# A change to a kernel

A Trainium2 kernel in raw Bass. Each change is traced through the code before it is run; then its result is given, and at the end why.

## The inputs

From the reference program:

~~~python
D_MODEL = 1024
BATCH = 1
SEQ = 128
DEPTH = 1
DEC_BATCH = 1
DEC_SEQ = 512
PAST_LEN = 256
GRID_W = 64
RET_HEADS = 4
RET_KD = D_MODEL // 8
RET_VD = D_MODEL // 4
RET_CHUNK = 128
DIFF_HEADS = 8
DIFF_HD = D_MODEL // 16
Q_BLOCK = 128
ROPE_BASE = 10000.0
N_GROUPS = 4
EXPERTS_PER_GROUP = 8
N_EXPERTS = N_GROUPS * EXPERTS_PER_GROUP
EXPERT_TOP_K = 2
EXPERT_FF = D_MODEL // 4
NORM_EPS = 1e-6
RET_QK_W = RET_HEADS * RET_KD
RET_V_W = RET_HEADS * RET_VD
DIFF_QK_W = DIFF_HEADS * 2 * DIFF_HD
DIFF_V_W = DIFF_HEADS * 2 * DIFF_HD
IN_WIDTHS = (RET_QK_W, RET_QK_W, RET_V_W, RET_V_W, DIFF_QK_W, DIFF_QK_W, DIFF_V_W, D_MODEL, D_MODEL)
IN_SPLITS = tuple(sum(IN_WIDTHS[:i + 1]) for i in range(len(IN_WIDTHS) - 1))
IN_W = sum(IN_WIDTHS)
kernel_name = 'hybrid_retention_diffattn_hmoe_diffusion_step'
F32 = jnp.float32
~~~

The reference program's inputs, by name, type and shape:

~~~text
x_prompt: float32 [1, 128, 1024]
x_sample: float32 [1, 512, 1024]
cache_diff_k: float32 [1, 1, 256, 8, 2, 64]
cache_diff_v: float32 [1, 1, 256, 8, 128]
state_ret_fwd: float32 [1, 1, 4, 128, 256]
state_ret_bwd: float32 [1, 1, 4, 128, 256]
c: float32 [1, 1024]
c_ctx: float32 [1024]
w_ada: float32 [1, 1024, 6144]
b_ada: float32 [1, 6144]
norm1_g: float32 [1, 1024]
norm2_g: float32 [1, 1024]
w_in: float32 [1, 1024, 8192]
ret_decay_fwd: float32 [1, 4]
ret_decay_bwd: float32 [1, 4]
ret_norm_g: float32 [1, 1024]
diff_lambda_q1: float32 [1, 64]
diff_lambda_k1: float32 [1, 64]
diff_lambda_q2: float32 [1, 64]
diff_lambda_k2: float32 [1, 64]
diff_subln_g: float32 [1, 128]
w_ret_o: float32 [1, 1024, 1024]
w_diff_o: float32 [1, 1024, 1024]
w_o: float32 [1, 1024, 1024]
router_group_w: float32 [1, 1024, 4]
router_group_b: float32 [1, 4]
router_expert_w: float32 [1, 1024, 32]
router_expert_b: float32 [1, 32]
moe_w_gate: float32 [1, 32, 1024, 256]
moe_w_up: float32 [1, 32, 1024, 256]
moe_w_down: float32 [1, 32, 256, 1024]
final_norm_g: float32 [1024]
~~~

## The kernel

This version passes the check below. Parts that the changes do not touch are left out, as marked.

~~~python
from contextlib import ExitStack
import numpy as np
import concourse.bass as bass
from concourse import mybir
F32 = mybir.dt.float32
F32R = mybir.dt.float32r
I32 = mybir.dt.int32
U32 = mybir.dt.uint32
ALU = mybir.AluOpType
ACT = mybir.ActivationFunctionType
AXX = mybir.AxisListType.X
P = 128
D = 1024
KC = D // P
NT = 5
PT = NT - 1
N512 = 512
N256 = 256
RH, RK, RV = 4, 128, 256
AH, DH = 8, 64
CTX = 256
KEYS = 512 + CTX
GRP, EPG, NE, FF = 4, 8, 32, 256
BLK = 64
PAIRS = NE // 2
# ... lines 26 to 31 stand in the diff
    i = np.arange(P, dtype=np.float32)
    rel = i[None, :] - i[:, None]
    s = np.float32(RK ** -0.5)
# ... lines 35 to 51 left out
    at, off = 0, {}
    for k, v in parts.items():
        off[k] = (at, at + v.shape[1])
        at += v.shape[1]
    r = {}
    r["before"] = (i[:, None] < i[None, :]) * 1.0
# ... lines 58 to 68 stand in the diff
        roff[k] = (at, at + v.shape[1])
        at += v.shape[1]
    return np.ascontiguousarray(main, np.float32), off, np.ascontiguousarray(route, np.float32), roff
def build(nc, a, o, coff, roff, nconst, nroute):
    ctx = ExitStack()
    with ctx:
        sem_names = {}
        def sem(name):
            s = ctx.enter_context(nc.semaphore(name))
            sem_names[name] = s
            return s
        def sb(name, shape, dt=F32):
            return ctx.enter_context(nc.sbuf_tensor(name, shape, dt))
        KB = 256
        arena_base = -(-nc.sbuf_base // 32) * 32
        arena = sb("arena", [P, 198 * KB])
        def at(kb, n, kb_end=None):
            v = arena[:, int(kb * KB):int(kb * KB) + n]
            return v
        def split_at(name, kb, k, n, dt=F32R):
            return nc.alloc_sbuf_tensor_at(name, [P, k, n], dt, offset=arena_base + int(kb * 1024))
# ... lines 90 to 104 left out
        left = {}
# ... lines 106 to 134 left out
        x1 = tiles(0, NT, D)
        g1_rows = tiles(20, 2, D)
        merge_t = tiles(76, 2, N256)
        h2T = at(118, KC * NT * P).rearrange("p (k t) -> p k t", k=KC)
# ... lines 139 to 150 stand in the diff
        act_t, act_s = tiles(134, 2, FF), tiles(136, 2, FF)
        act_a, act_aT = tiles(194, 2, FF), [at(196 + i, 2 * P).rearrange("p (k n) -> p k n", k=2) for i in range(2)]
        g2_rows, fin_row = tiles(118, 2, D), at(126, D)
        fin_t = tiles(162, 2, D)
        y1, y2 = tiles(28, NT, D), tiles(48, NT, D)
        scr_at = [178]
        def scratch(n):
            v = at(scr_at[0], n)
            scr_at[0] += -(-n // 8) / 32
            return v
# ... lines 161 to 164 left out
        hot = scratch(2 * NT * NE).rearrange("p (k t n) -> p k t n", k=2, t=NT)
        e_max, e_idx = scratch(2 * NT).rearrange("p (k t) -> p k t", k=2), scratch(2 * NT).rearrange("p (k t) -> p k t", k=2)
        e_x, e_den = scratch(NT), scratch(NT)
        e_any = scratch(NT * NE).rearrange("p (t n) -> p t n", t=NT)
        rank_m = scratch(NT * NE).rearrange("p (t n) -> p t n", t=NT)
        prod = scratch(2 * NT * NE).rearrange("p (k t n) -> p k t n", k=2, t=NT)
        cnt_a, cnt_b, over_at = [scratch(NE) for _ in range(3)]
        pads = [scratch(NE + 16) for _ in range(3)]
        over, over_end = pads[0][:, 16:16 + NE], pads[1][:, 16:16 + NE]
        cmp9 = scratch(NE * 9).rearrange("p (e m) -> p e m", m=9)
# ... lines 175 to 193 stand in the diff
        neg_half = sb("neg_half", [P, 48])
        cols = sb("cols", [P, 25])
        modc = sb("modc", [P, 48, 2])
        mul1 = sb("mul1", [P, KC, 2])
# ... lines 198 to 209 left out
        B = lambda i: ps[:, i, :]
        psf = ps[:].rearrange("p b n -> p (b n)")
# ... lines 212 to 218 stand in the diff
                   dk1=4608, dv0=5120, dv1=5632, gr0=6144, gr1=6656, gd0=7168, gd1=7680)
        SECTIONS = ["rq", "rk", "rv0", "rv1", "dq0", "dk0", "dv0", "rg0", "rg1", "gr0", "gr1", "gd0", "gd1", "dq1", "dk1", "dv1",
# ... lines 221 to 290 left out
        for s, hh, half in (("rg0", 0, None), ("rg0", 1, None), ("rg1", 0, 0), ("rg1", 1, 1)):
# ... lines 292 to 357 left out
        def final_engine(n):
            kind, what = dense[n][0], dense[n][1]
# ... lines 360 to 407 left out
        ld_ada = [sem(f"ld_ada{i}") for i in range(KC)]
        ld_state, ld_ctx = sem("ld_state"), [sem("ld_ctx0"), sem("ld_ctx1")]
        act_set, dve_set, pool_set, pe_set = sem("act_set"), sem("dve_set"), sem("pool_set"), sem("pe_set")
        dve_chain, act_chain, pool_chain = sem("dve_chain"), sem("act_chain"), sem("pool_chain")
        ssq_ready, rstd_ready, xn_ready = sem("ssq_ready"), sem("rstd_ready"), sem("xn_ready")
        pe_ada, ada_rows, pe_modT, mod_cols = sem("pe_ada"), sem("ada_rows"), sem("pe_modT"), sem("mod_cols")
        pe_dense, freed_a, freed_d = sem("pe_dense"), sem("freed_a"), sem("freed_d")
        rope_done, gate_done, merged = sem("rope_done"), sem("gate_done"), sem("merged")
        pe_u, u_read, u_keys = sem("pe_u"), sem("u_read"), sem("u_keys")
        pe_rt, rt_read, q_scaled = sem("pe_rt"), sem("rt_read"), sem("q_scaled")
        pe_sc, sc_masked, pe_o, o_read = sem("pe_sc"), sem("sc_masked"), sem("pe_o"), sem("o_read")
        o_stats, o_rstd, o_normed = sem("o_stats"), sem("o_rstd"), sem("o_normed")
        pe_scores, max_ready, exp_done, mixed_ready = sem("pe_scores"), sem("max_ready"), sem("exp_done"), sem("mixed_ready")
        tanh_done = sem("tanh_done")
        w_rounded, w_split, x_rounded, x_split = sem("w_rounded"), sem("w_split"), sem("x_rounded"), sem("x_split")
        st_gate, ld_gr, ld_gd = [sem(f"st_gate{i}") for i in range(4)], [sem(f"ld_gr{i}") for i in range(4)], sem("ld_gd")
# ... lines 424 to 430 stand in the diff
            ("st_sq2", "pool2", "h2_ready", "pe_h2", "h2_read", "pe_logits"))
        route_d, route_a, pe_rank, pe_table, idx_ready = (sem(x) for x in
# ... lines 433 to 450 stand in the diff
            e, v = freed[n]
            eng.wait_ge(freed_a if e == "A" else freed_d, v)
        def free(ins, n):
            ins.then_inc(freed_a if freed[n][0] == "A" else freed_d, 1)
        @block.sync
        def _(sp):
# ... lines 457 to 459 left out
            for r0, v in ((0, a["c"][0]), (8, a["c_ctx"]), (16, a["norm1_g"][0]), (24, a["norm2_g"][0]),
                          (32, a["ret_norm_g"][0])):
                sp.dma_start(rows[r0:r0 + 8, :], vec(v)).then_inc(ld_small, 16)
# ... lines 463 to 490 left out
            def mod_out():
# ... lines 492 to 496 left out
                sp.wait_ge(pe_ada, 3 * KC)
                sp.dma_start(states_b[:, 3, :].rearrange("p (h e) -> p h e", h=RH),
                             a["state_ret_bwd"][0, 0].rearrange("h d e -> d h e")).then_inc(ld_state, 16)
                sp.wait_ge(st_mod, 16 * 8)
# ... lines 501 to 511 stand in the diff
                             state_out[:, i, :].rearrange("p (h e) -> p h e", h=RH)).then_inc(st_ret, 16)
            def keys_out(half):
# ... lines 514 to 520 left out
            def gate_out(n):
                _, s, t, hh = dense[n]
# ... lines 523 to 526 left out
            def load_gate(v):
                _, s, t, hh = dense[wr_items[v]]
# ... lines 529 to 536 left out
            def residual():
# ... lines 538 to 542 left out
                for t in range(NT):
                    src = a["x_prompt"][0] if t == PT else a["x_sample"][0][t * P:(t + 1) * P, :]
                    sp.dma_start(x1[:, t, :], src).then_inc(ld_x1, 16)
                for s in range(2):
# ... lines 547 to 555 stand in the diff
            for e in plan:
                if e[0] == "ada":
                    i = e[1] * KC + e[2]
# ... lines 559 to 564 left out
                elif e[0] == "ret_end":
# ... lines 566 to 572 stand in the diff
                    sp.dma_start(h2_dram[t * P:(t + 1) * P, :], h2[t % 2]).then_inc(st_h2[t % 2], 16)
# ... lines 574 to 580 left out
                elif e[0] == "dense":
# ... lines 582 to 606 left out
                        load_expert(3, 3)
# ... lines 608 to 615 stand in the diff
                    elif item == ("T4", "m", PT, 1):
                        sp.wait_ge(pe_dense, n + 1)
                        for i in range(2):
                            sp.dma_start(scale2[:, i, :], mod_dram[i, 4 * D:5 * D].partition_broadcast(P)).then_inc(ld_row2, 16)
                            sp.dma_start(shift2[:, i, :], mod_dram[i, 3 * D:4 * D].partition_broadcast(P)).then_inc(ld_row2, 16)
            sp.wait_ge(h2_ready, NT)
            load_expert(4, 4)
            sp.wait_ge(pe_logits, NT)
            load_gate_up(5, 5)
# ... lines 625 to 653 stand in the diff
            with sp.If(n_over > 0):
                with sp.Fori(0, OVER // 2) as j:
                    with sp.If(n_over > 2 * j):
                        sp.wait_ge(ov_free, j + 1)
# ... lines 658 to 681 stand in the diff
        @block.tensor
        def _(pe):
# ... lines 684 to 708 left out
            def dense_item(n):
# ... lines 710 to 713 left out
                if item[0] == "mm":
                    _, s, t, hh = item
# ... lines 716 to 721 left out
                    _, x_hi, x_lo = left[kind]
# ... lines 723 to 726 left out
                else:
                    _, what, t, half = item
# ... lines 729 to 742 left out
                    else:
                        if what == "h":
                            pe.wait_ge(xn_ready, t + 1)
                            buf = xn
                        elif what == "o":
                            pe.wait_ge(gate_done, gate_at[(f"rg{half}", t, 1)])
                            buf = ret
                        elif what == "od":
                            pe.wait_ge(od_scaled, 4 * (half + 1))
                            buf = od
                        else:
                            pe.wait_ge(merged, 3 * NT + t + 1)
                            buf = merge
# ... lines 756 to 759 left out
            def update(e):
                _, u, half, b = e
# ... lines 762 to 896 left out
            pe.wait_ge(route_d, 3)
            pe.matmul(B(3)[:, 0:NT * NE], R("before"), e_any.rearrange("p t n -> p (t n)"), start=True, stop=True)
# ... lines 899 to 905 stand in the diff
                    mm = pe.transpose(B(k // 4)[:, (k % 4) * P:(k % 4 + 1) * P], xg[:, slot, k * P:(k + 1) * P], ident)
                return mm
# ... lines 908 to 915 stand in the diff
                    mm = pe.transpose(B(4)[:, k * P:(k + 1) * P], act_a[:, slot, k * P:(k + 1) * P], ident)
                return mm
            def down(slot, e0):
# ... lines 919 to 924 left out
            def pair_gathered(p, par, turn):
                pe.wait_ge(ld_xg[par], 16 * turn + 16)
                pe.wait_ge(xt_read, p)
                gathered(par).then_inc(pe_xt, 1)
            def pair(p, par, slot, turn, wturn, first=False, last=False):
                for i in range(2):
                    pe.wait_ge(ld_gu[slot + i], 32 * wturn + 32)
# ... lines 932 to 974 left out
        def _(act):
            chain = [0]
            def link(ins):
                chain[0] += 1
                ins.then_inc(act_chain, 1)
                act.wait_ge(act_chain, chain[0])
# ... lines 981 to 1005 left out
            def dense_item(n):
                item = dense[n]
                src = B(n % 2)
                if item[0] == "T4":
                    if freed[n][0] != "A":
                        return
                    _, what, t, half = item
# ... lines 1013 to 1046 left out
                _, s, t, hh = item
# ... lines 1048 to 1074 left out
                dst = {"rq": rq, "rk": rk, "rv": rv, "dq": dq, "dk": dk, "dv": dv}[kind]
                c0 = N256 * hh + (N512 * int(s[2]) if kind == "rv" else 0)
# ... lines 1077 to 1084 stand in the diff
                if e[0] == "dense":
                    dense_item(e[1])
                elif e[0] == "split":
                    high_part(*e[1:])
                elif e[0] == "Q":
# ... lines 1090 to 1093 left out
                    act.activation(psf[:, 3 * N512:5 * N512], x1[:, t, :], ACT.Square, accum_out=ssq[:, t:t + 1]).then_inc(st_sq2, 1)
# ... lines 1095 to 1121 left out
                elif e[0] == "S":
# ... lines 1123 to 1128 left out
                    for c in range(2):
                        act.activation(probs[:, c, 0:n], score[c][:, 0:n], ACT.Exp, bias=neg_mx[:, s % 2, c:c + 1],
                                       scale=DH ** -0.5, accum_out=den[:, s % 2, c:c + 1]).then_inc(exp_done, 1)
# ... lines 1132 to 1184 left out
            act.wait_ge(st_y[0], 16 * PAIRS // 2)
            act.wait_ge(st_y[1], 16 * PAIRS // 2)
            with act.If(n_over > 0):
                with act.Fori(0, OVER // 2) as j:
                    with act.If(n_over > 2 * j):
                        act.wait_ge(ov_xt, j + 1)
                        for i in range(2):
                            ins = act.copy(xgT[0][:, 4 * i:4 * i + 4, :], B(i).rearrange("p (k n) -> p k n", k=4))
                        ins.then_inc(ov_xr, 1)
                        act.wait_ge(ov_gu, j + 1)
                        act.activation(act_t[:, 0, :], B(2)[:, 0:FF], ACT.Tanh, scale=0.5).then_inc(ov_tanh, 1)
# ... lines 1196 to 1215 stand in the diff
            def link(ins):
                chain[0] += 1
                ins.then_inc(dve_chain, 1)
                dve.wait_ge(dve_chain, chain[0])
# ... lines 1220 to 1255 left out
            def ada_rows_out(r):
# ... lines 1257 to 1261 left out
                dst = modc[:, 16 * r:16 * r + 16, :].rearrange("p (j m) s -> p m j s", m=4)
# ... lines 1263 to 1269 left out
            def dense_item(n):
                item = dense[n]
                src = B(n % 2)
                if item[0] == "T4":
                    if freed[n][0] != "D":
                        return
                    _, what, t, half = item
# ... lines 1277 to 1294 left out
                _, s, t, hh = item
                kind = s[:2]
                c0 = N512 * int(s[2]) if len(s) > 2 else 0
                if kind in ("dq", "dk") and t < PT and hh == 1:
# ... lines 1299 to 1306 left out
                    for i in range(4):
                        ins = dve.tensor_tensor(tmp[i], x[:, :, :, i // 2, :], cs[i % 2], ALU.mult)
                    link(ins)
                    dve.tensor_tensor(x[:, :, :, 0, :], tmp[0], tmp[3], ALU.subtract)
                    ins = dve.tensor_tensor(x[:, :, :, 1, :], tmp[1], tmp[2], ALU.add)
# ... lines 1312 to 1354 left out
            def low_part(what, t, half):
                dve.wait_ge(x_rounded, split_n[(what, t, half)])
# ... lines 1357 to 1359 left out
            def router_input(t):
                if t == 0:
                    dve.wait_ge(ld_route, 16 * 6)
                    dve.wait_ge(ld_row2, 16 * 4)
                    for i in range(2):
                        ins = dve.scalar_tensor_tensor(out=scale2[:, i, :], in0=scale2[:, i, :], scalar=1.0, in1=n2_row,
                                                       op0=ALU.add, op1=ALU.mult)
                    link(ins)
                i = 1 if t == PT else 0
                dve.wait_ge(pool2, t + 1)
# ... lines 1370 to 1378 stand in the diff
                    dense_item(e[1])
                elif e[0] == "split":
# ... lines 1381 to 1390 left out
                elif e[0] == "U":
                    _, u, half, b = e
# ... lines 1393 to 1402 left out
                    else:
                        for i in range(2):
# ... lines 1405 to 1408 left out
                            ins = dve.scalar_tensor_tensor(out=new[:, h * RV:(h + 1) * RV], in0=old[:, h * RV:(h + 1) * RV],
# ... lines 1410 to 1469 left out
            def ramp_row(ap, lead=NE):
                return ap.unsqueeze(1).to_broadcast([P, lead, ap.shape[1]])
            def over_last(ap, n):
                return ap.unsqueeze(2).to_broadcast([P, ap.shape[1], n])
            def ramp(name, lead):
                r = R(name)
                return r.unsqueeze(1).to_broadcast([P, lead, r.shape[1]])
# ... lines 1477 to 1523 left out
            def pick(dst, table):
                for k in range(2):
                    ins = dve.tensor_tensor(prod[:, k, :, :], hot[:, k, :, :], table, ALU.mult)
# ... lines 1527 to 1535 left out
            link(dve.tensor_tensor(ob_s, ob_s, ei, ALU.subtract))
            link(dve.scalar_tensor_tensor(out=ob_s, in0=ob_s, scalar=NE - 1.0, in1=has, op0=ALU.add, op1=ALU.mult))
# ... lines 1538 to 1566 stand in the diff
                if not first:
                    dve.wait_ge(st_y[par], 16 * turn)
# ... lines 1569 to 1575 stand in the diff
            with dve.Fori(1, PAIRS // 2) as i:
                for par in range(2):
                    pair(2 * i + par, par, i)
            n_over = dve.value_load(n_ov[0:1, 0:1], min_val=0, max_val=OVER)
            dve.wait_ge(st_y[0], 16 * PAIRS // 2)
            dve.wait_ge(st_y[1], 16 * PAIRS // 2)
            with dve.If(n_over > 0):
# ... lines 1583 to 1618 stand in the diff
            def link(ins):
                chain[0] += 1
                ins.then_inc(pool_chain, 1)
                pool.wait_ge(pool_chain, chain[0])
# ... lines 1623 to 1625 left out
            pool.tensor_tensor(rstd[:], msq[:], neg_half[:, 0:NT], ALU.pow).then_inc(rstd_ready, 1)
# ... lines 1627 to 1667 left out
            def inverse_root(t, done):
                link(pool.tensor_scalar(msq[:, t:t + 1], ssq[:, t:t + 1], 1.0 / D, EPS, ALU.mult, ALU.add))
                pool.tensor_tensor(rstd[:, t:t + 1], msq[:, t:t + 1], neg_half[:, 0:1], ALU.pow).then_inc(done, 1)
            for t in range(NT):
                pool.wait_ge(st_sq2, t + 1)
                inverse_root(t, pool2)
# ... lines 1674 to 1710 stand in the diff
        "router_group_w", "router_group_b", "router_expert_w", "router_expert_b", "moe_w_gate", "moe_w_up",
        "moe_w_down", "final_norm_g"]
# ... lines 1713 to 1726 left out
~~~

## The check

Each version is built for the chip and then run in the instruction-level simulator with its race detector on. The run must end, and the outputs must be finite and agree with the reference within bounds. A version can fail by a data race, a semaphore race, a deadlock, NaN or inf, wrong values, a read of memory that it has not written, or a refusal by the build. The simulator fills memory that was never written with NaN and refuses most reads of bytes that still belong to an earlier tile. The race detector takes semaphore waits and drains, with what follows from them, as order. Queue order serves between TensorE's matmuls and transposes, except in the row-tile case below; on another engine it does not order a compute instruction's write after an earlier compute instruction's read, whatever the distance. It also counts as data races, when nothing orders them, two engines on one PSUM bank and 32-partition quadrant, reads included; two matmuls from different row tiles of one tiling mode into one bank and quadrant; and two Pool instructions in which different Q7 cores both read or both write the same 16 partitions, the cores being counted from each operand's start partition. A wait on an engine's compute instruction covers its earlier compute instructions. Most reads of SBUF or PSUM bytes last written under another tensor's name are refused, padding included.

## Change 1, to the kernel above

~~~diff
--- before.py
+++ after.py
@@ -26,6 +26,7 @@
 OVER = 20
 SLOTS = (NE + OVER) * BLK
 NPAIR = (NE + OVER) // 2
+NOWHERE = 4096
 EPS = 1e-6
 BIG = 1e30
 def host_constants():
@@ -58,11 +59,11 @@
     r["ones"] = np.ones((P, P))
     r["ramp128"] = np.broadcast_to(i, (P, P))
     r["ramp32"] = np.broadcast_to(np.arange(32), (P, 32))
-    r["ramp26"] = np.broadcast_to(np.arange(NPAIR), (P, NPAIR))
     r["x64"] = np.broadcast_to(64 * np.arange(1, 10), (P, 9))
     r["x128"] = np.broadcast_to(128 * np.arange(1, NPAIR), (P, NPAIR - 1))
-    r["ramp20"] = np.broadcast_to(np.arange(OVER), (P, OVER))
-    r["token"] = np.arange(NT)[None, :] * P + i[:, None]
+    token = np.tile(np.arange(NT)[None, :] * P + i[:, None], (1, 2))
+    r["from_row"] = token - NOWHERE
+    r["to_row"] = token + np.repeat(np.arange(2) * NT * P, NT)[None, :] - NOWHERE
     route = np.concatenate([np.asarray(v, np.float32) for v in r.values()], 1)
     at, roff = 0, {}
     for k, v in r.items():
@@ -139,12 +140,13 @@
         scale2, shift2 = tiles(162, 2, D), tiles(170, 2, D)
         h2 = [at(158, D), at(80, D)]
         n2_row = h2[1]
+        rows_of = lambda v: v.rearrange("p (k q) -> p q k", k=KC)
         assert nroute <= 2 * KB
         route = at(78, nroute)
         R = lambda k: route[:, roff[k][0]:roff[k][1]]
         rw = at(84, KC * 36).rearrange("p (k n) -> p k n", k=KC)
         rb = at(85.25, 36)
-        w_gu = [at(k, KC * 2 * FF).rearrange("p (k g f) -> p k g f", k=KC, g=2) for k in (28, 52, 86, 138, 162, 118)]
+        w_gu = [at(k, KC * 2 * FF).rearrange("p (g k f) -> p g k f", k=KC, g=2) for k in (28, 52, 86, 138, 162, 118)]
         w_dn = [at(k, 2 * D).rearrange("p (k n) -> p k n", k=2) for k in (44, 68, 102, 110, 20, 154)]
         xg, xgT = tiles(178, 2, D), [at(186 + 4 * i, D).rearrange("p (k n) -> p k n", k=KC) for i in range(2)]
         y_out = tiles(76, 2, D)
@@ -175,19 +177,16 @@
         cmp_r = scratch(2 * NT * 9).rearrange("p (x m) -> p x m", m=9)
         rk_s, ob_s, qq, slot, pair_i, pos_i, has = [scratch(2 * NT) for _ in range(7)]
         cmp_p = scratch(2 * NT * (NPAIR - 1)).rearrange("p (x m) -> p x m", m=NPAIR - 1)
-        hot_kb = scr_at[0]
-        scratch(2 * NT * P)
-        hot_pos = split_at("hot_places", hot_kb, 2 * NT, P)
-        val_kb = scr_at[0]
-        scratch(2 * NT * NPAIR)
-        val_pair = split_at("tokens_by_pair", val_kb, 2 * NT, NPAIR)
+        hot_pos = scratch(2 * NT * P).rearrange("p (x n) -> p x n", n=P)
+        by_pair = scratch(2 * NT * 3 * NPAIR).rearrange("p (x v n) -> p x v n", v=3, n=NPAIR)
         own_pair = scratch(2 * NT * NPAIR).rearrange("p (x n) -> p x n", n=NPAIR)
-        ov_cmp = scratch(OVER * NE).rearrange("p (j e) -> p j e", j=OVER)
+        ov_cmp = hot_pos[:, 0:OVER * NE // P, :].rearrange("p x n -> p (x n)").rearrange("p (j e) -> p j e", j=OVER)
         ov_f, n_ov_f = scratch(OVER), scratch(1)
         assert scr_at[0] <= 198, scr_at[0]
         row_idx = sb("row_idx", [P, NPAIR], U32)
         idx_now = sb("idx_now", [P, 1], U32)
-        y_idx = sb("y_idx", [P, 2 * NT], U32)
+        to_idx, to_now = sb("to_idx", [P, NPAIR], U32), sb("to_now", [P, 1], U32)
+        w_slot = at(84, NPAIR)
         w_tok = sb("w_tok", [P, 2, NT])
         ov_exp, n_ov = sb("ov_exp", [P, OVER], I32), sb("n_ov", [P, 1], I32)
         ssq, msq, rstd = sb("ssq", [P, NT]), sb("msq", [P, NT]), sb("rstd", [P, NT])
@@ -212,7 +211,7 @@
         score = [psf[:, 2 * N512:2 * N512 + KEYS], psf[:, 2 * N512 + KEYS:2 * N512 + 2 * KEYS]]
         h2_dram = nc.dram_tensor("h2_rows", [NT * P, D], F32).ap()
         gates_dram = nc.dram_tensor("gates", [2, P, NT, D], F32).ap()
-        y_dram = nc.dram_tensor("y_rows", [SLOTS, D], F32).ap()
+        y_dram = nc.dram_tensor("y_rows", [2 * NT * P, D], F32).ap()
         mod_dram = nc.dram_tensor("mod_rows_dram", [2, 6 * D], F32).ap()
         w_in = a["w_in"][0]
         off = dict(rq=0, rk=512, rv0=1024, rv1=1536, rg0=2048, rg1=2560, dq0=3072, dq1=3584, dk0=4096,
@@ -424,7 +423,6 @@
         pe_at, at_read, pe_pv, pv_read = sem("pe_at"), sem("at_read"), sem("pe_pv"), sem("pv_read")
         od_scaled, x1_ready = sem("od_scaled"), sem("x1_ready")
         st_mod, st_ret, st_kv = sem("st_mod"), sem("st_ret"), [sem("st_kv0"), sem("st_kv1")]
-        st_fill = sem("st_fill")
         st_h2 = [sem("st_h2_0"), sem("st_h2_1")]
         ld_x1, ld_g1, ld_route, ld_row2 = sem("ld_x1"), sem("ld_g1"), sem("ld_route"), sem("ld_row2")
         st_sq2, pool2, h2_ready, pe_h2, h2_read, pe_logits = (sem(x) for x in
@@ -433,18 +431,18 @@
             ("route_d", "route_a", "pe_rank", "pe_table", "idx_ready"))
         ld_gu, ld_dn = [sem(f"ld_gu{i}") for i in range(6)], [sem(f"ld_dn{i}") for i in range(6)]
         ld_xg = [sem("ld_xg0"), sem("ld_xg1")]
-        ov_take = sem("ov_take")
         pe_xt, xt_read, pe_gu, gu_tanh, gu_act, pe_aT, aT_read, pe_dn, y_a, y_d = (sem(x) for x in
             ("pe_xt", "xt_read", "pe_gu", "gu_tanh", "gu_act", "pe_aT", "aT_read", "pe_dn", "y_a", "y_d"))
         gu_half = sem("gu_half")
         st_y = [sem("st_y0"), sem("st_y1")]
-        (ov_free, ov_idx, ov_x, ov_w, ov_xt, ov_xr, ov_gu, ov_tanh, ov_half, ov_act, ov_aT, ov_ar, ov_dn, ov_ya,
-         ov_yd, ov_st, ov_over) = (sem("ov_" + x) for x in ("free", "idx", "x", "w", "xt", "xr", "gu", "tanh", "half",
-                                   "act", "aT", "ar", "dn", "ya", "yd", "st", "over"))
+        (ov_free, ov_idx, ov_x, ov_w, ov_xt, ov_xr, ov_gu, ov_tanh, ov_half, ov_act, ov_aT, ov_ar, ov_dn, ov_y,
+         ov_st, ov_over) = (sem("ov_" + x) for x in ("free", "idx", "x", "w", "xt", "xr", "gu", "tanh", "half",
+                                   "act", "aT", "ar", "dn", "y", "st", "over"))
         ld_y = [sem(f"ld_y{t}") for t in range(NT)]
-        y_used, fin_sq, fin_rstd, fin_ready, ld_fin = (sem(x) for x in ("y_used", "fin_sq", "fin_rstd", "fin_ready", "ld_fin"))
-        y_scaled, y_sum, y_gated = sem("y_scaled"), sem("y_sum"), sem("y_gated")
-        st_fin = [sem("st_fin0"), sem("st_fin1")]
+        ov_take = sem("ov_take")
+        x2_ready, fin_sq, fin_rstd, fin_ready, ld_fin = (sem(x) for x in ("x2_ready", "fin_sq", "fin_rstd", "fin_ready", "ld_fin"))
+        fin_scaled = sem("fin_scaled")
+        st_fin = sem("st_fin")
         n_freed = {"A": count["A"], "D": count["D"]}
         block = ctx.enter_context(nc.Block())
         def wait_freed(eng, n):
@@ -501,11 +499,6 @@
                 sp.wait_ge(ada_rows, 3)
                 sp.dma_start(state_f.rearrange("p (h e) -> p h e", h=RH),
                              a["state_ret_fwd"][0, 0].rearrange("h d e -> d h e")).then_inc(ld_state, 16)
-            def fill_out():
-                for i in range(OVER * BLK // (NT * P)):
-                    r0 = NE * BLK + i * NT * P
-                    sp.dma_start(y_dram[r0:r0 + NT * P, :].rearrange("(p k) n -> p (k n)", k=NT),
-                                 left["h"][1][:].bitcast(F32).rearrange("p t n -> p (t n)")).then_inc(st_fill, 16)
             def state_out_dma(i):
                 sp.wait_ge(u_read, 2 * (3 + i) + 2)
                 sp.dma_start(o[("out_ret_f", "out_ret_b")[i]][0, 0].rearrange("h d e -> d h e"),
@@ -547,9 +540,9 @@
                     sp.dma_start(g1_rows[:, s, :], mod_dram[s, 2 * D:3 * D].partition_broadcast(P)).then_inc(ld_g1, 16)
             def load_gate_up(e, slot):
                 for g, w in enumerate((a["moe_w_gate"], a["moe_w_up"])):
-                    sp.dma_start(w_gu[slot][:, :, g, :], w[0, e].rearrange("(k p) f -> p k f", p=P)).then_inc(ld_gu[slot], 16)
+                    sp.dma_start(w_gu[slot][:, g, :, :], w[0, e].rearrange("(p k) f -> p k f", p=P)).then_inc(ld_gu[slot], 16)
             def load_down(e, slot):
-                sp.dma_start(w_dn[slot], a["moe_w_down"][0, e].rearrange("(k p) n -> p k n", p=P)).then_inc(ld_dn[slot], 16)
+                sp.dma_start(w_dn[slot], a["moe_w_down"][0, e].rearrange("(p k) n -> p k n", p=P)).then_inc(ld_dn[slot], 16)
             def load_expert(e, slot):
                 load_gate_up(e, slot)
                 load_down(e, slot)
@@ -566,7 +559,6 @@
                     sp.wait_ge(pe_rt, NT)
                     sp.wait_ge(u_keys, len(UPDATES))
                     load_ctx(0)
-                    fill_out()
                 elif e[0] == "N":
                     t = e[1]
                     sp.wait_ge(h2_ready, t + 1)
@@ -608,8 +600,8 @@
                     elif n == last_of["wd1"]:
                         sp.wait_ge(pe_dense, n + 1)
                         sp.dma_start(route, a["route"]).then_inc(ld_route, 16)
-                        sp.dma_start(rw[:, :, 0:GRP], a["router_group_w"][0].rearrange("(k p) n -> p k n", p=P)).then_inc(ld_route, 16)
-                        sp.dma_start(rw[:, :, GRP:36], a["router_expert_w"][0].rearrange("(k p) n -> p k n", p=P)).then_inc(ld_route, 16)
+                        sp.dma_start(rw[:, :, 0:GRP], a["router_group_w"][0].rearrange("(p k) n -> p k n", p=P)).then_inc(ld_route, 16)
+                        sp.dma_start(rw[:, :, GRP:36], a["router_expert_w"][0].rearrange("(p k) n -> p k n", p=P)).then_inc(ld_route, 16)
                         sp.dma_start(rb[:, 0:GRP], a["router_group_b"][0].partition_broadcast(P)).then_inc(ld_route, 16)
                         sp.dma_start(rb[:, GRP:36], a["router_expert_b"][0].partition_broadcast(P)).then_inc(ld_route, 16)
                         sp.dma_start(n2_row, a["norm2_g"][0].partition_broadcast(P)).then_inc(ld_route, 16)
@@ -625,29 +617,23 @@
             sp.wait_ge(st_h2[0], 16 * 3)
             sp.wait_ge(st_h2[1], 16 * 2)
             load_down(5, 5)
-            def pair_io(p, par, into=None):
-                if into:
-                    sp.wait_ge(pe_gu, p + 1)
-                    for i in range(2):
-                        load_gate_up(into[0] + i, into[1] + i)
-                    sp.wait_ge(pe_dn, p + 1)
-                    for i in range(2):
-                        load_down(into[0] + i, into[1] + i)
-                sp.wait_ge(y_a, p + 1)
-                sp.wait_ge(y_d, p + 1)
-                sp.dma_start(y_dram[bass.ds(p * P, P), :], y_out[:, par, :]).then_inc(st_y[par], 16)
-            pair_io(0, 0, (6, 0))
-            pair_io(1, 1, (8, 2))
-            pair_io(2, 0)
+            def next_weights(p, e, slot):
+                sp.wait_ge(pe_gu, p + 1)
+                for i in range(2):
+                    load_gate_up(e + i, slot + i)
+                sp.wait_ge(pe_dn, p + 1)
+                for i in range(2):
+                    load_down(e + i, slot + i)
+            next_weights(0, 6, 0)
+            next_weights(1, 8, 2)
+            sp.wait_ge(pe_dn, 3)
             for i in range(2):
                 sp.dma_start(g2_rows[:, i, :], mod_dram[i, 5 * D:6 * D].partition_broadcast(P)).then_inc(ld_fin, 16)
             sp.dma_start(fin_row, a["final_norm_g"].partition_broadcast(P)).then_inc(ld_fin, 16)
             with sp.Fori(0, (PAIRS - 6) // 2) as i:
-                pair_io(2 * i + 3, 1, (4 * i + 10, 0))
-                pair_io(2 * i + 4, 0, (4 * i + 12, 2))
-            pair_io(PAIRS - 3, 1, (NE - 2, 0))
-            pair_io(PAIRS - 2, 0)
-            pair_io(PAIRS - 1, 1)
+                next_weights(2 * i + 3, 4 * i + 10, 0)
+                next_weights(2 * i + 4, 4 * i + 12, 2)
+            next_weights(PAIRS - 3, NE - 2, 0)
             for par in range(2):
                 sp.wait_ge(st_y[par], 16 * PAIRS // 2)
             n_over = sp.value_load(n_ov[0:1, 0:1], min_val=0, max_val=OVER)
@@ -658,24 +644,22 @@
                         for i in range(2):
                             e = sp.value_load(ov_exp[0:1, bass.ds(2 * j + i, 1)], min_val=0, max_val=NE - 1)
                             for g, w in enumerate((a["moe_w_gate"], a["moe_w_up"])):
-                                sp.dma_start(w_gu[i][:, :, g, :], w[0, bass.ds(e, 1)].rearrange("o (k p) f -> p (o k) f", p=P)).then_inc(ov_w, 16)
-                            sp.dma_start(w_dn[i], a["moe_w_down"][0, bass.ds(e, 1)].rearrange("o (k p) n -> p (o k) n", p=P)).then_inc(ov_w, 16)
-                        sp.wait_ge(ov_ya, j + 1)
-                        sp.wait_ge(ov_yd, j + 1)
-                        sp.dma_start(y_dram[bass.ds((j + PAIRS) * P, P), :], y_out[:, 0, :]).then_inc(ov_st, 16)
+                                sp.dma_start(w_gu[i][:, g, :, :], w[0, bass.ds(e, 1)].rearrange("o (p k) f -> p (o k) f", p=P)).then_inc(ov_w, 16)
+                            sp.dma_start(w_dn[i], a["moe_w_down"][0, bass.ds(e, 1)].rearrange("o (p k) n -> p (o k) n", p=P)).then_inc(ov_w, 16)
                         sp.wait_ge(ov_st, 16 * j + 16)
                         sp.sem_inc(ov_free, 1)
                     with sp.Else():
                         sp.nop()
             with sp.Else():
                 sp.nop()
-            sp.sem_inc(ov_over, 1)
+            sp.wait_ge(ov_over, 1)
+            for t in range(NT):
+                sp.dma_start(y1[:, t, :], y_dram[t * P:(t + 1) * P, :]).then_inc(ld_y[t], 16)
             for t in range(NT):
                 sp.wait_ge(fin_ready, t + 1)
                 dst = o["out_p"][0] if t == PT else o["out_s"][0][t * P:(t + 1) * P, :]
-                sp.dma_start(dst, fin_t[:, t % 2, :]).then_inc(st_fin[t % 2], 16)
-            sp.wait_ge(st_fin[0], 16 * 3)
-            sp.wait_ge(st_fin[1], 16 * 2)
+                sp.dma_start(dst, y2[:, t, :]).then_inc(st_fin, 16)
+            sp.wait_ge(st_fin, 16 * NT)
             sp.wait_ge(st_ret, 16 * 2)
             sp.wait_ge(st_kv[0], 16 * 2)
             sp.wait_ge(st_kv[1], 16 * 2)
@@ -899,7 +883,12 @@
             pe.matmul(B(4)[:, 0:NT * NE], R("ones"), e_any.rearrange("p t n -> p (t n)"), start=True, stop=True).then_inc(pe_rank, 1)
             pe.wait_ge(route_d, 4)
             for x in range(2 * NT):
-                mm = pe.matmul(B(5)[:, 0:NPAIR], hot_pos[:, x, :], val_pair[:, x, :], start=(x == 0), stop=(x == 2 * NT - 1))
+                mm = pe.matmul(B(5)[:, 0:2 * NPAIR], hot_pos[:, x, :], by_pair[:, x, 0:2, :].rearrange("p v n -> p (v n)"),
+                               start=(x == 0), stop=(x == 2 * NT - 1))
+            mm.then_inc(pe_table, 1)
+            pe.wait_ge(route_d, 5)
+            for x in range(2 * NT):
+                mm = pe.matmul(B(7)[:, 0:NPAIR], hot_pos[:, x, :], by_pair[:, x, 2, :], start=(x == 0), stop=(x == 2 * NT - 1))
             mm.then_inc(pe_table, 1)
             def gathered(slot):
                 for k in range(KC):
@@ -908,8 +897,8 @@
             def gate_up(slot, e0, bank_at):
                 for k in range(KC):
                     for i in range(2):
-                        mm = pe.matmul(B(bank_at)[BLK * i:BLK * (i + 1), :], xgT[slot][:, k, BLK * i:BLK * (i + 1)],
-                                       w_gu[e0 + i][:, k, :, :].rearrange("p g f -> p (g f)"), start=(k == 0), stop=(k == KC - 1))
+                        mm = pe.matmul(B(bank_at)[BLK * i:BLK * (i + 1), :].rearrange("p (g f) -> p g f", g=2), xgT[slot][:, k, BLK * i:BLK * (i + 1)],
+                                       w_gu[e0 + i][:, :, k, :], start=(k == 0), stop=(k == KC - 1))
                 return mm
             def hidden(slot):
                 for k in range(2):
@@ -1077,8 +1066,6 @@
                 free(act.copy(dst[:, t, c0:c0 + N256], src), n)
             def high_part(what, t, half):
                 wait_freed(act, where[("T4", what, t, half)])
-                if what == "o" and t == 0 and half == 0:
-                    act.wait_ge(st_fill, 16 * 2)
                 c = slice(N512 * half, N512 * (half + 1))
                 act.copy(left[what][1][:, t, c], left[what][0][:, t, c]).then_inc(x_rounded, 1)
             for e in plan:
@@ -1196,20 +1183,21 @@
                         act.wait_ge(ov_aT, j + 1)
                         act.copy(act_aT[0], B(4)[:, 0:2 * P].rearrange("p (k n) -> p k n", k=2)).then_inc(ov_ar, 1)
                         act.wait_ge(ov_dn, j + 1)
-                        act.copy(y_out[:, 0, 0:N512], B(5)).then_inc(ov_ya, 1)
+                        act.copy(y_out[:, 0, 0:N512], B(5)).then_inc(ov_y, 1)
                     with act.Else():
                         act.nop()
             with act.Else():
                 act.nop()
-            def first_rows(t):
-                act.wait_ge(ld_y[t], 32)
-                act.activation(y1[:, t, :], y1[:, t, :], ACT.Copy, scale=w_tok[:, 0, t:t + 1]).then_inc(y_scaled, 1)
-            first_rows(0)
+            def scaled_out(t):
+                act.wait_ge(fin_rstd, t + 1)
+                act.wait_ge(fin_scaled, t + 1)
+                act.activation(y2[:, t, :], y2[:, t, :], ACT.Copy, scale=rstd[:, t:t + 1]).then_inc(fin_ready, 1)
             for t in range(NT):
-                if t + 1 < NT:
-                    first_rows(t + 1)
-                act.wait_ge(y_used, t + 1)
+                act.wait_ge(x2_ready, t + 1)
                 act.activation(y1[:, t, :], x1[:, t, :], ACT.Square, accum_out=ssq[:, t:t + 1]).then_inc(fin_sq, 1)
+                if t:
+                    scaled_out(t - 1)
+            scaled_out(NT - 1)
         @block.vector
         def _(dve):
             chain = [0]
@@ -1370,9 +1358,10 @@
                 if t >= 2:
                     dve.wait_ge(pe_h2, t - 1)
                     dve.wait_ge(st_h2[t % 2], 16 * (t // 2))
-                link(dve.scalar_tensor_tensor(out=h2[t % 2], in0=x1[:, t, :], scalar=rstd[:, t:t + 1], in1=scale2[:, i, :],
-                                              op0=ALU.mult, op1=ALU.mult))
-                dve.tensor_tensor(h2[t % 2], h2[t % 2], shift2[:, i, :], ALU.add).then_inc(h2_ready, 1)
+                by_row = lambda v: v.rearrange("p (q k) -> p q k", k=KC)
+                link(dve.scalar_tensor_tensor(out=rows_of(h2[t % 2]), in0=by_row(x1[:, t, :]), scalar=rstd[:, t:t + 1],
+                                              in1=by_row(scale2[:, i, :]), op0=ALU.mult, op1=ALU.mult))
+                dve.tensor_tensor(rows_of(h2[t % 2]), rows_of(h2[t % 2]), by_row(shift2[:, i, :]), ALU.add).then_inc(h2_ready, 1)
             n_read = 0
             for e in plan:
                 if e[0] == "dense":
@@ -1538,29 +1527,34 @@
             link(dve.tensor_tensor(ob_s, ob_s, ei, ALU.add))
             link(dve.tensor_tensor(ob_s, ob_s, qq, ALU.subtract))
             link(dve.scalar_tensor_tensor(out=slot, in0=ob_s, scalar=float(BLK), in1=rk_s, op0=ALU.mult, op1=ALU.add))
-            link(dve.tensor_copy(y_idx[:], slot))
             link(dve.tensor_tensor(cmp_p, over_last(slot, NPAIR - 1), ramp("x128", 2 * NT), ALU.is_ge))
             link(dve.tensor_reduce(pair_i, cmp_p, AXX, ALU.add))
             link(dve.scalar_tensor_tensor(out=pos_i, in0=pair_i, scalar=-float(P), in1=slot, op0=ALU.mult, op1=ALU.add))
             link(dve.tensor_tensor(hot_pos[:], over_last(pos_i, P), ramp("ramp128", 2 * NT), ALU.is_equal))
-            link(dve.tensor_tensor(own_pair, over_last(pair_i, NPAIR), ramp("ramp26", 2 * NT), ALU.is_equal))
-            for k in range(2):
-                ins = dve.tensor_tensor(val_pair[:, k * NT:(k + 1) * NT, :], own_pair[:, k * NT:(k + 1) * NT, :],
-                                        over_last(R("token"), NPAIR), ALU.mult)
-            ins.then_inc(route_d, 1)
-            link(dve.tensor_tensor(ov_cmp, ramp_row(over_end, OVER), over_last(R("ramp20"), NE), ALU.is_le))
+            link(dve.tensor_tensor(own_pair, over_last(pair_i, NPAIR),
+                                   R("ramp32")[:, 0:NPAIR].unsqueeze(1).to_broadcast([P, 2 * NT, NPAIR]), ALU.is_equal))
+            dve.tensor_tensor(by_pair[:, :, 0, :], own_pair, over_last(R("from_row"), NPAIR), ALU.mult)
+            dve.tensor_tensor(by_pair[:, :, 1, :], own_pair, over_last(R("to_row"), NPAIR), ALU.mult).then_inc(route_d, 1)
+            dve.tensor_tensor(by_pair[:, :, 2, :], own_pair, over_last(w_tok[:].rearrange("p k t -> p (k t)"), NPAIR),
+                              ALU.mult).then_inc(route_d, 1)
+            dve.wait_ge(pe_table, 1)
+            dve.tensor_scalar(row_idx[:], B(5)[:, 0:NPAIR], float(NOWHERE), None, ALU.add)
+            dve.tensor_scalar(to_idx[:], B(5)[:, NPAIR:2 * NPAIR], float(NOWHERE), None, ALU.add).then_inc(idx_ready, 1)
+            dve.wait_ge(pe_table, 2)
+            link(dve.tensor_scalar(w_slot, B(7)[:, 0:NPAIR], 0.5, None, ALU.mult))
+            link(dve.tensor_tensor(ov_cmp, ramp_row(over_end, OVER), over_last(R("ramp32")[:, 0:OVER], NE), ALU.is_le))
             link(dve.tensor_reduce(ov_f, ov_cmp, AXX, ALU.add))
             link(dve.tensor_scalar(ov_f, ov_f, NE - 1.0, None, ALU.min))
             link(dve.tensor_copy(ov_exp[:], ov_f))
             link(dve.tensor_copy(n_ov[:], over_end[:, NE - 1:NE]))
-            dve.wait_ge(pe_table, 1)
-            dve.tensor_copy(row_idx[:], B(5)[:, 0:NPAIR]).then_inc(idx_ready, 1)
-            def silu_up(src, par, wait, done):
+            def silu_up(src, par, wait, done, column):
                 ins = dve.scalar_tensor_tensor(out=act_s[:, par, :], in0=act_t[:, par, :], scalar=1.0, in1=src[:, 0:FF],
                                                op0=ALU.add, op1=ALU.mult)
                 ins.then_inc(wait[0], 1)
                 dve.wait_ge(wait[0], wait[1])
-                dve.scalar_tensor_tensor(out=act_a[:, par, :], in0=act_s[:, par, :], scalar=0.5, in1=src[:, FF:2 * FF],
+                pairs_of = lambda v: v.rearrange("p (q k) -> p q k", k=2)
+                dve.scalar_tensor_tensor(out=act_a[:, par, :].rearrange("p (k q) -> p q k", k=2), in0=pairs_of(act_s[:, par, :]),
+                                         scalar=w_slot[:, bass.ds(column, 1)], in1=pairs_of(src[:, FF:2 * FF]),
                                          op0=ALU.mult, op1=ALU.mult).then_inc(done, 1)
             def pair_rows(p, par, turn, first=False):
                 dve.wait_ge(pe_dn, p + 1)
@@ -1569,7 +1563,7 @@
                 dve.tensor_copy(y_out[:, par, N512:D], B(6)).then_inc(y_d, 1)
             def pair(p, par, turn, first=False):
                 dve.wait_ge(gu_tanh, p + 1)
-                silu_up(B(2 + par), par, (gu_half, p + 1), gu_act)
+                silu_up(B(2 + par), par, (gu_half, p + 1), gu_act, p)
                 pair_rows(p, par, turn, first=first)
             pair(0, 0, 0, first=True)
             pair(1, 1, 0, first=True)
@@ -1583,36 +1577,23 @@
                 with dve.Fori(0, OVER // 2) as j:
                     with dve.If(n_over > 2 * j):
                         dve.wait_ge(ov_free, j + 1)
+                        dve.tensor_copy(to_now[:], to_idx[:, bass.ds(j + PAIRS, 1)])
                         dve.tensor_copy(idx_now[:], row_idx[:, bass.ds(j + PAIRS, 1)]).then_inc(ov_idx, 1)
                         dve.wait_ge(ov_tanh, j + 1)
-                        silu_up(B(2), 0, (ov_half, j + 1), ov_act)
+                        silu_up(B(2), 0, (ov_half, j + 1), ov_act, j + PAIRS)
                         dve.wait_ge(ov_dn, j + 1)
-                        dve.tensor_copy(y_out[:, 0, N512:D], B(6)).then_inc(ov_yd, 1)
+                        dve.tensor_copy(y_out[:, 0, N512:D], B(6)).then_inc(ov_y, 1)
                     with dve.Else():
                         dve.nop()
             with dve.Else():
                 dve.nop()
-            def last(t):
-                dve.wait_ge(fin_rstd, t + 1)
-                if t >= 2:
-                    dve.wait_ge(st_fin[t % 2], 16 * (t // 2))
-                dve.scalar_tensor_tensor(out=fin_t[:, t % 2, :], in0=x1[:, t, :], scalar=rstd[:, t:t + 1], in1=fin_row,
-                                         op0=ALU.mult, op1=ALU.mult).then_inc(fin_ready, 1)
             dve.wait_ge(ld_fin, 16 * 3)
-            def add(t):
-                dve.wait_ge(y_gated, t + 1)
-                dve.tensor_tensor(x1[:, t, :], x1[:, t, :], y1[:, t, :], ALU.add).then_inc(y_used, 1)
             for t in range(NT):
-                dve.wait_ge(y_scaled, t + 1)
-                dve.scalar_tensor_tensor(out=y1[:, t, :], in0=y2[:, t, :], scalar=w_tok[:, 1, t:t + 1], in1=y1[:, t, :],
-                                         op0=ALU.mult, op1=ALU.add).then_inc(y_sum, 1)
-                if t:
-                    add(t - 1)
-                if t > 1:
-                    last(t - 2)
-            add(NT - 1)
-            last(NT - 2)
-            last(NT - 1)
+                dve.wait_ge(ld_y[t], 32)
+                link(dve.tensor_tensor(y1[:, t, :], y1[:, t, :], g2_rows[:, 1 if t == PT else 0, :], ALU.mult))
+                dve.tensor_tensor(x1[:, t, :], x1[:, t, :], y1[:, t, :], ALU.add).then_inc(x2_ready, 1)
+                dve.wait_ge(x2_ready, t + 1)
+                dve.tensor_tensor(y2[:, t, :], x1[:, t, :], fin_row, ALU.mult).then_inc(fin_scaled, 1)
         @block.gpsimd
         def _(pool):
             chain = [0]
@@ -1674,37 +1655,50 @@
             pool.wait_ge(idx_ready, 1)
             pool.wait_ge(st_h2[0], 16 * 3)
             pool.wait_ge(st_h2[1], 16 * 2)
-            for p in range(PAIRS):
+            last_row, last_place = pool.to_reg(NT * P - 1), pool.to_reg(2 * NT * P - 1)
+            def rows_in(p):
                 if p >= 2:
                     pool.wait_ge(pe_xt, p - 1)
-                pool.indirect_dma_start(xg[:, p % 2, :], None, h2_dram, bass.IndirectOffsetOnAxis(ap=row_idx[:, p:p + 1], axis=0)).then_inc(ld_xg[p % 2], 16)
+                pool.indirect_dma_start(xg[:, p % 2, :], None, h2_dram, bass.IndirectOffsetOnAxis(ap=row_idx[:, p:p + 1], axis=0),
+                                        bounds_check=last_row, oob_is_err=False).then_inc(ld_xg[p % 2], 16)
+            def rows_out(p):
+                pool.wait_ge(y_a, p + 1)
+                pool.wait_ge(y_d, p + 1)
+                pool.indirect_dma_start(y_dram, bass.IndirectOffsetOnAxis(ap=to_idx[:, p:p + 1], axis=0), y_out[:, p % 2, :], None,
+                                        bounds_check=last_place, oob_is_err=False).then_inc(st_y[p % 2], 16)
+            rows_in(0)
+            rows_in(1)
+            for p in range(PAIRS):
+                if p + 2 < PAIRS:
+                    rows_in(p + 2)
+                rows_out(p)
             pool.sem_inc(ov_free, 1)
             pool.wait_ge(pe_xt, PAIRS)
+            for par in range(2):
+                pool.wait_ge(st_y[par], 16 * PAIRS // 2)
             n_over = pool.value_load(n_ov[0:1, 0:1], min_val=0, max_val=OVER)
             with pool.If(n_over > 0):
                 with pool.Fori(0, OVER // 2) as j:
                     with pool.If(n_over > 2 * j):
                         pool.wait_ge(ov_idx, j + 1)
                         pool.sem_inc(ov_take, 1)
-                        pool.indirect_dma_start(xg[:, 0, :], None, h2_dram, bass.IndirectOffsetOnAxis(ap=idx_now[:], axis=0)).then_inc(ov_x, 16)
+                        pool.indirect_dma_start(xg[:, 0, :], None, h2_dram, bass.IndirectOffsetOnAxis(ap=idx_now[:], axis=0),
+                                                bounds_check=last_row, oob_is_err=False).then_inc(ov_x, 16)
+                        pool.wait_ge(ov_y, 2 * j + 2)
+                        pool.sem_inc(ov_take, 1)
+                        pool.indirect_dma_start(y_dram, bass.IndirectOffsetOnAxis(ap=to_now[:], axis=0), y_out[:, 0, :], None,
+                                                bounds_check=last_place, oob_is_err=False).then_inc(ov_st, 16)
                     with pool.Else():
                         pool.nop()
             with pool.Else():
                 pool.nop()
-            pool.wait_ge(ov_over, 1)
+            pool.sem_inc(ov_over, 1)
             for t in range(NT):
-                for k, buf in enumerate((y1, y2)):
-                    pool.indirect_dma_start(buf[:, t, :], None, y_dram,
-                                            bass.IndirectOffsetOnAxis(ap=y_idx[:, k * NT + t:k * NT + t + 1], axis=0)).then_inc(ld_y[t], 16)
-            pool.wait_ge(ld_fin, 16 * 3)
+                pool.wait_ge(ld_y[t], 16)
+                pool.dma_start(y1[:, t, :], y_dram[(NT + t) * P:(NT + t + 1) * P, :], accum_op=ALU.add).then_inc(ld_y[t], 16)
             for t in range(NT):
-                pool.wait_ge(y_sum, t + 1)
-                pool.tensor_tensor(y1[:, t, :], y1[:, t, :], g2_rows[:, 1 if t == PT else 0, :], ALU.mult).then_inc(y_gated, 1)
-                if t:
-                    pool.wait_ge(fin_sq, t)
-                    inverse_root(t - 1, fin_rstd)
-            pool.wait_ge(fin_sq, NT)
-            inverse_root(NT - 1, fin_rstd)
+                pool.wait_ge(fin_sq, t + 1)
+                inverse_root(t, fin_rstd)
 _INS = ["x_prompt", "x_sample", "cache_diff_k", "cache_diff_v", "state_ret_fwd", "state_ret_bwd", "c", "c_ctx", "w_ada",
         "b_ada", "norm1_g", "norm2_g", "w_in", "ret_decay_fwd", "ret_decay_bwd", "ret_norm_g", "diff_lambda_q1",
         "diff_lambda_k1", "diff_lambda_q2", "diff_lambda_k2", "diff_subln_g", "w_ret_o", "w_diff_o", "w_o",
~~~

### Trace

1. Hunks in order.
 - `NOWHERE = 4096`. Route constants lose `ramp26`, `ramp20` and `token`, and gain `from_row` and `to_row` (10 columns each).
 - `rows_of`, `w_gu` as (g k f).
 - Scratch: `hot_pos` becomes plain arena scratch, `by_pair` is 2*NT*3*NPAIR, `ov_cmp` is laid over `hot_pos`. New `to_idx`, `to_now`, and `w_slot` at KB 84; `y_idx` is gone.
 - `y_dram` is 1280 rows. `st_fill`, `fill_out` and the `ov_ya`/`ov_yd` pair go; `ov_y`, `x2_ready` and `fin_scaled` come.
 - SP: (p k) weight loads, `next_weights`, y loads, the `st_fin` stores.
 - PE: table matmuls into B(5) (52 columns) and B(7) (26 columns), `pe_table` reaching 2.
 - ACT: no fill wait, `scaled_out`.
 - DVE: permuted h2, index building with `idx_ready` moved earlier, `silu_up` with `w_slot`, a new ending.
 - Pool: bounded gathers, row scatters, overflow scatter, accumulating load into y1.

2. Weight order. `"(p k) f -> p k f"` puts model dimension 8p+k at [p, k]. `rows_of(h2)` writes position k*128+q from column 8q+k, so transpose chunk k, partition q holds dimension 8q+k. Router weights use the same split. `act_a` with k=2 places hidden unit 2q+k at k*128+q, matching the `w_dn` load. Values agree. The gate/up operand `w_gu[e0 + i][:, :, k, :]` is 2x256 against an output split 2x256; shapes agree, 512 fp32 in one bank.

3. Index values. An occupied slot sums one term, token-4096, and adding 4096 gives the token, exact in fp32. An empty slot sums to 0 and gives 4096, which exceeds bounds 639 and 1279, so it is skipped. `to_row` spans 0..1279, one row per (token, choice), so the 1280 rows of `y_dram` are covered if every choice gets a slot. The 0.5 in `w_slot` stands for the removed 0.5 in `silu_up`. These close.

4. Scratch total, in floats from KB 178, each rounded to 8: `hot` 640, `e_max` and `e_idx` 32, `e_x` and `e_den` 16, `e_any` 160, `rank_m` 160, `prod` 640, three counters 96 (reaching 1744), three `pads` 144 (1888), `cmp9` 288 (2176), `cmp_r` 96 (2272), seven of 16 (2384), `cmp_p` 256 (2640), `hot_pos` 1280 (3920), `by_pair` 784 (4704), `own_pair` 264 (4968), `ov_f` 24 and `n_ov_f` 8 (5000). The limit is 20*256 = 5120, so 480 bytes remain. The old list comes to 2640+1280+264+264+640+24+8 = 5120, exactly full. Since the passing code satisfied the assert, lines 161 to 164 can have added nothing through `scratch`. The positions above are therefore fixed.

5. What shares these floats? `xg` at 178 covers 0..2047, slot 1 being 1024..2047. `xgT[0]` is 2048..3071 and `xgT[1]` is 3072..4095. `act_a` starts at 4096. `over_end = pads[1][:, 16:16 + NE]`: `pads[1]` starts at 1792, so `over_end` is 1808..1839, inside `xg[:, 1, :]`, columns 784..815.

6. Is `over_end` dead before `xg` slot 1 is filled? DVE order is now: `to_idx` with `.then_inc(idx_ready, 1)`, then `dve.wait_ge(pe_table, 2)`, then `w_slot`, then `ov_cmp` from `ramp_row(over_end, OVER)`, two `ov_f` steps, `ov_exp`, and last `dve.tensor_copy(n_ov[:], over_end[:, NE - 1:NE])`. In the earlier version `idx_ready` came after all of these; now it comes before them.

7. Pool side: `pool.wait_ge(idx_ready, 1)`, `st_h2[0]` at 48, `st_h2[1]` at 32, register loads, `rows_in(0)`, `rows_in(1)`. For p = 0 and 1 the `pe_xt` wait is skipped. The `st_h2` counts belong to h2 stores before routing and say nothing about DVE's tail. So the gather into `xg[:, 1, :]` is released by `idx_ready` = 1 alone, while DVE still has to read floats 1808..1839. Nothing orders that DMA write against either read of `over_end`. Both operands span all 128 partitions, and occupied rows really are overwritten. This is a write beside an unordered earlier read, on any schedule.

8. Second place: `ov_cmp` is `hot_pos[:, 0:5, :]`, floats 2640..3279. ACT's copies into `xgT[0]` (2048..3071) and `xgT[1]` (3072..4095) depend on `pe_xt`. PE issues those transposes after its second table group, but does not wait for DVE's `ov_cmp` write and reduction; the printed PE lines wait on `ld_xg` and `xt_read`. So DVE's write and read of `ov_cmp` are unordered with ACT's first `xgT` copy too. The second table group itself closes: `pe_table` 2 precedes `ov_cmp`, and `hot_pos` lies outside `xg`.

9. Skipped gather rows: for pairs 0 and 1 an empty slot keeps whatever `xg` held, namely routing scratch and its alignment padding. For example `e_max` uses 10 of 16 floats. Whether that padding was ever written, and under which name, depends on earlier layouts in lines left out. No finding rests on it; at most it comes after the gather of step 7.

10. PSUM: B(5) is read by DVE before `idx_ready`, and down-projection writes come after the gathers, so that closes. B(7) is read for `w_slot` after `pe_table` 2; its later use does not show. `w_slot` at KB 84 lies past `y_out` (76..84) and before `w_gu[2]` at 86; the `rw` bytes there are dead once the logits are done. It is written by DVE before DVE's `silu_up` reads, with a `link`.

11. Main expert loop: pair 0 has `rows_in(2)` waiting `pe_xt` 1, then `rows_out(0)` waiting `y_a` 1 and `y_d` 1. Pair 7 has `rows_in(9)` waiting `pe_xt` 8. Pair 15 only scatters. No cycle shows: `pe_xt` for p+1 needs only `ld_xg`, already issued. Each `st_y[par]` ends at 16*8 = 128, the value awaited. In the overflow loop both `ov_y` increments per turn precede the wait for `2 * j + 2`, so the count is unambiguous.

12. Ending: SP loads y1 after `ov_over`. Pool waits `ld_y[t]` 16, then issues the accumulating DMA, and DVE waits 32. The Trainium skill's DMA page requires accumulation to be issued from GpSimd and an earlier writer's semaphore to be awaited; both hold. `x2_ready`, `fin_sq`, `fin_rstd`, `fin_scaled`, `fin_ready` chain t = 0..4 without a cycle, and `st_fin` ends at 80.

13. Weighing: steps 6 and 7 give a certain missing order, met at the first two gathers, before any expert arithmetic; step 8 is a second, slightly later one. Stale empty rows are only possible and come after. Forecast: the race detector reports the gather into `xg` slot 1 (over `pads[1]`) against DVE's late reads of `over_end`, or the `ov_cmp`/`xgT` pair.

Verdict before the run: it fails with a data race (chance of passing: 5 in 100).

### Result

The version failed with a data race.

~~~text
RaceCondition: Single-core race (core 0)
READ(arena) without proper synchronization with prior op WRITE(arena) that updates ld_xg1 to 16, but this READ only waited on ld_xg1 >= 0. The prior op is SDMA packets on SWDGE queue 0 (qPoolDynamic) engines 0,1,2,3,4,5,6,7,8,9,10,11,12,13,14,15 (#1 on engine 0).
Prior Instruction I-11539 :  PL DMACopy out=[dt.float32@arena_set+46592:[[50688, 128], [1, 1024]]] in=[dt.float32@h2_rows_set:[[1024, 640], [1, 1024]], dt.uint32@row_idx_set+1:[[26, 128], [1, 1]], R[Pool_val_639_11534]] queue=qPoolDynamic mode=Copy oob_is_err=False cce_op=AluOpType.bypass single_packet=False ant_dge_precooked=False  update:S[ld_xg1]+=16
Current Instruction I-11257 : DVE TensorTensor wait:S[dve_chain]>=226 out=[dt.float32@arena_set+48176:[[50688, 128], [1, 640]]] in=[dt.float32@arena_set+47344:[[50688, 128], [0, 20], [1, 32]], dt.float32@arena_set+20352:[[50688, 128], [1, 20], [0, 32]]] op=AluOpType.is_le  update:S[dve_chain]++1
~~~

## Trying a fix

Steps 6 and 7 found it: `ld_xg1` counts the gather at 46592 (xg slot 1), I-11257 reads `over_end` at 47344, arena float 1776 past KB 178. Restoring the late `idx_ready` also cures step 8. Zeroing `xg` covers step 9's skipped rows, likely unsafe leftovers.

~~~diff
--- before.py
+++ after.py
@@ -1538,7 +1538,4 @@
             dve.tensor_tensor(by_pair[:, :, 2, :], own_pair, over_last(w_tok[:].rearrange("p k t -> p (k t)"), NPAIR),
                               ALU.mult).then_inc(route_d, 1)
-            dve.wait_ge(pe_table, 1)
-            dve.tensor_scalar(row_idx[:], B(5)[:, 0:NPAIR], float(NOWHERE), None, ALU.add)
-            dve.tensor_scalar(to_idx[:], B(5)[:, NPAIR:2 * NPAIR], float(NOWHERE), None, ALU.add).then_inc(idx_ready, 1)
             dve.wait_ge(pe_table, 2)
             link(dve.tensor_scalar(w_slot, B(7)[:, 0:NPAIR], 0.5, None, ALU.mult))
@@ -1548,4 +1545,6 @@
             link(dve.tensor_copy(ov_exp[:], ov_f))
             link(dve.tensor_copy(n_ov[:], over_end[:, NE - 1:NE]))
+            dve.tensor_scalar(row_idx[:], B(5)[:, 0:NPAIR], float(NOWHERE), None, ALU.add)
+            dve.tensor_scalar(to_idx[:], B(5)[:, NPAIR:2 * NPAIR], float(NOWHERE), None, ALU.add).then_inc(idx_ready, 1)
             def silu_up(src, par, wait, done, column):
                 ins = dve.scalar_tensor_tensor(out=act_s[:, par, :], in0=act_t[:, par, :], scalar=1.0, in1=src[:, 0:FF],
@@ -1667,4 +1666,5 @@
                 pool.indirect_dma_start(y_dram, bass.IndirectOffsetOnAxis(ap=to_idx[:, p:p + 1], axis=0), y_out[:, p % 2, :], None,
                                         bounds_check=last_place, oob_is_err=False).then_inc(st_y[p % 2], 16)
+            link(pool.memset(xg[:, 0:2, :], 0.0))
             rows_in(0)
             rows_in(1)
~~~

`idx_ready` now follows every DVE read of `over_end` and `ov_cmp`, so the gathers and the `xgT` copies come after both. `pe_table` 2 also covers the first table group, and no wait cycle appears. The memset is linked before the gathers and takes no space. The remaining risk lies in code the first run never reached: row scatters into `y_dram`, B(7), the overflow loop and the new ending. Chance of passing: 66 in 100.

The patched version stopped with an error in the simulator.

~~~text
RuntimeError: Attempt to update semaphore #237 ld_y0 in software dma but it must start at 0 and instead its value is 16
~~~

### A second try, on top of the first

The first try's fault is gone: the run passed the gathers and reached the ending, where another fault now shows. The message says a software DMA updates `ld_y0` while it stands at 16, not 0. SP's `y1` load is issued from the sync queue and adds 16. Pool waits for that 16, then its `accum_op=ALU.add` DMA, a software one, first uses the same semaphore. The change mixed the two by replacing two Pool gathers per `ld_y[t]`. The Trainium skill's DMA page asks for a dedicated semaphore, 0 at first DMA use. The repair gives each accumulating DMA its own semaphore and lets DVE wait for it. Moving the plain loads to Pool would instead need Pool ordered after `ov_st` in the overflow loop, which so far SP alone awaits. All five tiles carry the slip.

~~~diff
--- before.py
+++ after.py
@@ -440,4 +440,5 @@
                                    "act", "aT", "ar", "dn", "y", "st", "over"))
         ld_y = [sem(f"ld_y{t}") for t in range(NT)]
+        y_added = [sem(f"y_added{t}") for t in range(NT)]
         ov_take = sem("ov_take")
         x2_ready, fin_sq, fin_rstd, fin_ready, ld_fin = (sem(x) for x in ("x2_ready", "fin_sq", "fin_rstd", "fin_ready", "ld_fin"))
@@ -1589,5 +1590,5 @@
             dve.wait_ge(ld_fin, 16 * 3)
             for t in range(NT):
-                dve.wait_ge(ld_y[t], 32)
+                dve.wait_ge(y_added[t], 16)
                 link(dve.tensor_tensor(y1[:, t, :], y1[:, t, :], g2_rows[:, 1 if t == PT else 0, :], ALU.mult))
                 dve.tensor_tensor(x1[:, t, :], x1[:, t, :], y1[:, t, :], ALU.add).then_inc(x2_ready, 1)
@@ -1696,5 +1697,5 @@
             for t in range(NT):
                 pool.wait_ge(ld_y[t], 16)
-                pool.dma_start(y1[:, t, :], y_dram[(NT + t) * P:(NT + t + 1) * P, :], accum_op=ALU.add).then_inc(ld_y[t], 16)
+                pool.dma_start(y1[:, t, :], y_dram[(NT + t) * P:(NT + t + 1) * P, :], accum_op=ALU.add).then_inc(y_added[t], 16)
             for t in range(NT):
                 pool.wait_ge(fin_sq, t + 1)
~~~

Each `y_added[t]` is 0 when its only DMA posts 16, and Pool's wait on `ld_y[t]` puts the plain load before the add, so DVE's one wait covers both. Five semaphores are added where the change had removed five on balance, so the count returns to that of the passing kernel. Wrong values or a later race in the ending remain possible, though its chain of waits closes. Chance of passing: 82 in 100.

The patched version passed the check.

The run confirms that the late `idx_ready` and the separate `y_added` semaphores cure both faults in the simulator; a chip was not tried. Given up is the overlap of the first gathers with DVE's overflow tables. The memset rests on a guess at left-out layouts, and no run tested it alone. The first forecast lists "B(7)" as "code the first run never reached", but DVE's `w_slot` read precedes the reported `ov_cmp` instruction.

## Why change 1 failed

Two rules decide the case. A DMA may overwrite bytes that an engine's compute instruction reads or writes only when semaphore waits or drains, with what follows from them, order it after that read or write, as the check's statement on synchronization has it. In the earlier kernel `idx_ready` was raised by the DVE instruction after the `n_ov` copy, which protected the reads of `over_end`. A chip could be harmed: a DMA that lands early can make `ov_exp` and `n_ov` garbage.

The second rule is that of the DMA page: one dedicated semaphore, 0 at its first DMA use. The message applies it to the software DMA: `ld_y0` had been 0 for SP's load, but stood at 16 when the software DMA came to it. Before the change both DMAs counted by each `ld_y[t]` were Pool gathers, so no other queue had raised it first.

The trace in hindsight. Steps 6 and 7 decided the first run and hold, apart from the positions. Step 4 is false: `hot` and `prod` "640" are 320 each (2*5*32), and lines 161 to 164 "can have added nothing" is wrong, since the message's address leaves 608 floats for them. The new total "5000" is 4968, leaving 608 bytes instead of "480"; the old list is 5088, not 5120. Step 5's "1808..1839" is 1776..1807, columns 752..783 and not "784..815"; `pads[1]` starts at 1760, not 1792. Step 7 repeats 1808..1839. Step 8's "2640..3279" is 2608..3247; its overlap with `xgT` stands on the printed lines, with ACT's waits left out, and in the patched version the late `idx_ready` orders it. Step 9 rested on left-out layouts; the patched version zeroes `xg`, so no run settles it. Step 11's "needs only `ld_xg`" leaves out PE's wait on `xt_read`, which step 8 names; nothing in the result turns on it. Step 12 tested the accumulating DMA for its issuing engine and its wait, and missed that `ld_y[t]` was no longer 0 when that DMA first used it.

To carry over. When a change raises a release semaphore earlier, list every later read or write by the same engine and check whether the released DMA's destination overlaps those bytes in a shared arena. When it moves a DMA to another issuing engine, check that each semaphore still serves one kind of DMA and is 0 when a software DMA first updates it.
